# A change to a kernel

A Trainium2 kernel in raw Bass. Each change is traced through the code before it is run; then its result is given, and at the end why.

## The inputs

From the reference program:

~~~python
D_MODEL = 1024
BATCH = 1
SEQ = 512
DEPTH = 2
N_MIXERS = 2
N_MLA_LAYERS = (DEPTH + 1) // 2
N_DIFF_LAYERS = DEPTH // 2
MLA_NOPE = 128
MLA_ROPE = 64
MLA_V = 128
MLA_HEADS = D_MODEL // MLA_V
MLA_Q_LORA = 384
MLA_KV_LORA = 256
MLA_ROPE_THETA = 10000.0
DIFF_HEAD_DIM = 64
DIFF_HEADS = D_MODEL // (2 * DIFF_HEAD_DIM)
DIFF_ROT_DIM = DIFF_HEAD_DIM // 4
ROPE_THETA = 500000.0
D_FF = 4 * D_MODEL
Q_BLOCK = 128
DEEPNORM_ALPHA = (2 * DEPTH) ** 0.25
DEEPNORM_BETA = (8 * DEPTH) ** -0.25
LN_EPS = 1e-5
RMS_EPS = 1e-6
CHUNK = 64
FOX_HEADS = 8
FOX_HEAD_DIM = D_MODEL // FOX_HEADS
RET_HEADS = 4
RET_QK_DIM = D_MODEL // RET_HEADS
RET_V_DIM = 2 * D_MODEL // RET_HEADS
D_FF_2 = -(-8 * D_MODEL // (3 * 256)) * 256
ROPE_BASE = 10000.0
EPS = 1e-6
N_FOX_LAYERS = (DEPTH + 1) // 2
N_RET_LAYERS = DEPTH // 2
_drawn_inputs = setup_inputs
def setup_inputs(seed=0):
    out = dict(first_inputs(seed))
    for name, value in second_inputs(seed + 1).items():
        if name != "x":
            out[name + "_2"] = value
    return out
def setup_inputs(seed=0):
    import zlib
    import numpy as np
    out = dict(_drawn_inputs(seed))
    spreads = {}
    factors = {'mla_q_norm': 8.0,
     'mla_kv_norm': 8.0,
     'diff_lambda_q2': 8.0,
     'diff_subln': 5.651,
     'final_norm_2': 23.687,
     'norm_ffn_2': 2.692,
     'norm_mix_2': 2.89}
    for name, (base, spread) in spreads.items():
        noise = np.random.default_rng([zlib.crc32(name.encode()), seed]).standard_normal(out[name].shape)
        drawn = base * np.exp(spread * noise) if base else spread * noise
        out[name] = __import__('jax').numpy.asarray(drawn.astype(out[name].dtype))
    for name, factor in factors.items():
        out[name] = (out[name] * factor).astype(out[name].dtype)
    return out
~~~

## The kernel

This version passes the check below. Parts that the changes do not touch are left out, as marked.

~~~python
import math
from contextlib import ExitStack
import concourse.bass as bass
import numpy as np
from concourse import mybir
F32 = mybir.dt.float32
F32R = mybir.dt.float32r
I32 = mybir.dt.int32
ACT = mybir.ActivationFunctionType
ALU = mybir.AluOpType
AX = mybir.AxisListType.X
P = 128
T = 512
TT = T // P
D = 1024
KC = D // P
PAIRS = 4
NOPE, ROPE, MV = 128, 64, 128
# ... lines 19 to 23 left out
RH, RDK, RDV = 4, 256, 512
# ... lines 25 to 47 left out
def score_tiles(t):
    tiles = []
    for bank, places in DIFF_SCORES if t == "diff" else PLAIN_SCORES:
        end = len(tiles) + len(places)
        tiles += [(q, n, bank, at, end) for q, n, at in places]
    return tiles
def query_tiles(t):
    counts = {}
    for n, (q, *_) in enumerate(score_tiles(t)):
        counts[q] = n + 1
    return sorted(counts.items(), key=lambda x: x[1])
LAST_BANKS = (4, 5, 6, 7, 0, 1, 2, 3)
def output_banks(t, p):
    if p == PAIRS - 1:
        return LAST_BANKS
# ... lines 63 to 65 left out
TAIL = [(0, n) for n in range(4)] + [(1, n) for n in range(4)] + [(0, n) for n in range(4, 8)] + [(1, n) for n in range(4, 8)]
TAIL_BANK = {x: (4, 5, 6, 7, 0, 1, 2, 3, 0, 1, 2, 3, 0, 1, 2, 3)[n] for n, x in enumerate(TAIL)}
TAIL_COUNT = {x: n + 1 for n, x in enumerate(TAIL)}
def tiles_complete(groups):
    return [KC * (groups - 2) + TAIL_COUNT[1, 2 * tile + 1] for tile in range(TT)]
def rows_complete(groups):
# ... lines 72 to 77 stand in the diff
    return 3 if head == HEADS - 1 else 7
def query_bank(t, p, j):
    if t == "mla":
        return (5, 4)[j] if p == 0 else 5
    return (0, 1)[j] if p == 0 else (5, 6)[j]
# ... lines 83 to 86 left out
def value_bank(t, p, half):
    if t == "mla":
        return (2, 3)[half] if p == 0 else (6, 5)[half]
    return (7, 5)[half] if p == 0 else (5, 6)[half]
def rotated_bank(p):
    return 1 if p == 0 else 5
def along(i, counts):
    counts = list(counts)
# ... lines 95 to 97 left out
    step = counts[1] - counts[0]
    assert counts == [counts[0] + step * n for n in range(len(counts))] and counts[0] > 0
    return i * step + counts[0] if step else counts[0]
def plan():
    units, blocks = [], []
    def unit(name, dmas=1):
        units.append((name, dmas))
    def done(name, *parts):
        blocks.extend((name, x) for x in parts)
# ... lines 107 to 134 left out
    def swiglu(t):
        for g in range(G2 + 1):
            if g < G2:
                unit(f"{t}.g{g}"), done(f"{t}.g{g}", 0, 1)
                unit(f"{t}.u{g}"), done(f"{t}.u{g}", 0, 1)
            if g:
                unit(f"{t}.d{g - 1}")
            if 0 < g < G2 - 1:
                done(f"{t}.d{g - 1}", *range(KC))
# ... lines 144 to 149 left out
    for h in range(RH + 1):
        if h < RH:
            for x in "qk":
                unit(f"ret.{x}{h}"), done(f"ret.{x}{h}", 0, 1)
            for x in "vg":
                for part in range(2):
# ... lines 156 to 162 stand in the diff
NU = len(UNITS)
INDEX = {name: n for n, (name, _) in enumerate(UNITS)}
BLOCK = {b: n + 1 for n, b in enumerate(BLOCKS)}
UNIT_DONE = {}
for (_name, _), _n in BLOCK.items():
    UNIT_DONE[_name] = max(_n, UNIT_DONE.get(_name, 0))
LANDED, _sum = [], [0, 0]
for _n, (_name, _dmas) in enumerate(UNITS):
# ... lines 171 to 173 left out
ONCE_PER_HEAD = {"q_in": HEADS, "k_in": HEADS, "o_hi": HEADS, "o_lo": HEADS, "row_rec": TT * HEADS, "values": HEADS,
                 "turned": 3 * HEADS, "turned_in": 3 * HEADS, "probs": TT * HEADS, "v_in": TT * PAIRS, "acc": KC * PAIRS}
SHARED = [
    ("layernorm", ("ln0", "ln1", "ln2", "ln3"),
     {"mean": TT, "centered": TT, "sq": TT, "std": TT, "rstd": TT, "done": TT}),
    ("input", ("mla", "ffn0", "diff", "ffn1", "fox", "sw0", "ret", "sw1"), {"h_hi": KC, "h_lo": KC}),
    ("input", ("ffn0", "diff", "ffn1", "fox", "sw0", "ret", "sw1"), {"h_turned": KC}),
    ("rms", ("fox", "sw0", "ret", "sw1", "out"), {"sq": TT, "std": TT, "rstd": TT, "normed": TT}),
    ("relu_mlp", ("ffn0", "ffn1"), {"relu": 2 * G1, "squared": 2 * G1, "a_hi": 2 * G1, "a_lo": 2 * G1, "acc": KC * G1}),
    ("swiglu", ("sw0", "sw1"), {"silu": 2 * G2, "prod": 2 * G2, "a_hi": 2 * G2, "a_lo": 2 * G2, "acc": KC * G2}),
# ... lines 184 to 199 left out
def after(names, by=1):
    return [UNITS[INDEX[n] + by][0] for n in names]
# ... lines 202 to 204 left out
def memory(nc, ctx, dram):
    def sb(name, shape, dt=F32):
        return ctx.enter_context(nc.sbuf_tensor(name, shape, dt))
# ... lines 208 to 214 left out
    def upto(name, n):
        return sem(name), n + COUNTED.get(name, (name, 0))[1]
    m.sem, m.upto = sem, upto
    m.bank = [ctx.enter_context(nc.psum_tensor(f"bank{n}", [P, 512], F32)) for n in range(8)]
# ... lines 219 to 221 left out
    m.act_hi, m.act_lo = sb("act_hi", [P, 7, T], F32R), sb("act_lo", [P, 7, T], F32R)
    tok = sb("tokbuf", [P, KC * T])
    m.sq = tok[:, :].rearrange("p (k t) -> p k t", k=KC)
    m.normed = tok[:, 0:2 * D].rearrange("p (t d) -> p t d", t=2)
# ... lines 226 to 231 left out
    def view(at, n, a=None):
# ... lines 233 to 269 left out
    at = ROWS[name][0] + n
    return m.cols[:, at:at + 1]
def weight(m, names, width, kc):
    s = slot(names)
    return tuple(w[:, s, 0:width].rearrange("p (k n) -> p k n", k=kc) for w in (m.w_hi, m.w_lo))
def sp_program(m, sp):
    d, s = m.dram, m.sem
    def raw(names, at, width, kc=None):
# ... lines 278 to 286 left out
    def rows(w, first, n, c0=0, c1=D):
# ... lines 288 to 300 left out
    for name, (at, n) in ROWS.items():
# ... lines 302 to 398 left out
    def beside_sw1():
        sp.wait_ge(*m.upto("sw1_normed", TT))
# ... lines 401 to 405 left out
    def ret_head(hs, i=None):
        at = (lambda first, width: along(i, [first + width * h for h in hs]) if i is not None else first + width * hs[0])
# ... lines 408 to 414 left out
    def ret_out(hs, i=None):
        for half in range(2):
            names = [f"ret.o{half}{h}" for h in hs]
            first = i * 4 if i is not None else 4 * hs[0]
# ... lines 419 to 425 left out
    for name, part, first in (("v10", 1, 2 * D), ("g00", 0, 4 * D), ("g10", 1, 4 * D)):
# ... lines 427 to 455 left out
def pe_weights(m, pe, names, i=None):
    pe.wait_ge(*m.upto("w_lo_ready", along(i, [INDEX[n] + 1 for n in names])))
def pe_features(m, out, w, c0, x, kc):
    mm = m.nc.tensor.matmul
    for k in range(kc):
        hi, lo = w[0][:, k, c0:c0 + P], w[1][:, k, c0:c0 + P]
        mm(out, hi, x[0][:, k, :], start=k == 0, stop=False)
        mm(out, hi, x[1][:, k, :], start=False, stop=False)
        last = mm(out, lo, x[0][:, k, :], start=False, stop=k == kc - 1)
    last.then_inc(m.sem("blocks_done"), 1)
def pe_tokens(m, out, w, x, kc, t, n=256, c0=0):
    mm = m.nc.tensor.matmul
    for k in range(kc):
        hi, lo = x[0][:, k, t * P:(t + 1) * P], x[1][:, k, t * P:(t + 1) * P]
        mm(out, hi, w[0][:, k, c0:c0 + n], start=k == 0, stop=False)
        mm(out, hi, w[1][:, k, c0:c0 + n], start=False, stop=False)
        last = mm(out, lo, w[0][:, k, c0:c0 + n], start=False, stop=k == kc - 1)
    return last
def pe_first_blocks(m, pe, t, blocks):
    mm = m.nc.tensor.matmul
# ... lines 476 to 480 left out
    for k in range(KC):
        pe.wait_ge(*m.upto(f"{t}_h_lo", k + 1))
        for out, w, c0 in blocks:
            last = mm(out, w[0][:, k, c0:c0 + P], m.h_lo[:, k, :], start=False, stop=k == KC - 1)
            if k == KC - 1:
                last.then_inc(m.sem("blocks_done"), 1)
def pe_input_turn(m, pe, t, made, source, half):
    s, b, nc = m.sem, m.bank, m.nc
    pe.wait_ge(*m.upto(made, 2 * half + 2))
    if half:
        pe.wait_ge(*m.upto(f"{t}_h_lo", 4))
    for j in range(4):
        for k in (2 * j, 2 * j + 1):
            for tile in (2 * half, 2 * half + 1):
                at = 256 * (k % 2) + P * (tile % 2)
                last = nc.tensor.transpose(b[4 + j][:, at:at + P], source(tile)[:, k * P:(k + 1) * P], m.ident)
        last.then_inc(s(f"{t}_h_turned"), 1)
def pe_input(m, pe, t, made, source, added, count, unit, turned=False):
    s, b, nc = m.sem, m.bank, m.nc
    mm = nc.tensor.matmul
    for half in range(2):
        if half or not turned:
            pe_input_turn(m, pe, t, made, source, half)
        pe_weights(m, pe, [unit])
        pe.wait_ge(*m.upto(added, count - 2))
        w, cols = weight(m, [unit], 2048, KC), slice(256 * half, 256 * half + 256)
        for j in range(2):
            for k in range(KC):
                if j == 0 and k % 2 == 0:
                    pe.wait_ge(*m.upto(f"{t}_h_hi", 4 * half + k // 2 + 1))
                    pe.wait_ge(*m.upto(f"{t}_h_lo", 4 * half + k // 2 + 1))
                hi, lo = w[0][:, k, j * P:(j + 1) * P], w[1][:, k, j * P:(j + 1) * P]
                mm(b[j][:, cols], hi, m.h_hi[:, k, cols], start=k == 0, stop=False)
                mm(b[j][:, cols], hi, m.h_lo[:, k, cols], start=False, stop=False)
                last = mm(b[j][:, cols], lo, m.h_hi[:, k, cols], start=False, stop=k == KC - 1)
            if half:
                last.then_inc(s("blocks_done"), 1)
def pe_last_groups(m, pe, t, groups, beside):
    names = [f"{t}.d{groups - 2}", f"{t}.d{groups - 1}"]
    base = KC * (groups - 2)
    for which, n in TAIL:
        at = 2 * ((groups - 2 + which) % 2)
# ... lines 523 to 531 left out
        pe_tokens(m, m.bank[TAIL_BANK[which, n]][:, :], weight(m, [names[which]], 2048, 2),
                  (m.act_hi[:, at:at + 2, :], m.act_lo[:, at:at + 2, :]), 2, n // 2, 512, 512 * (n % 2)).then_inc(m.sem("blocks_done"), 1)
# ... lines 534 to 539 left out
        last = m.nc.tensor.matmul(out[:, t:t + 1], squares[:, t * P:(t + 1) * P], m.ones[:, 0:1], start=True, stop=True)
# ... lines 541 to 543 left out
        last = m.nc.tensor.matmul(out[:, t * P:(t + 1) * P], m.ones[:, :], m.diag[:, t, :], start=True, stop=True)
    return last
def pe_start(m, pe):
# ... lines 547 to 566 left out
    for n, (first, summed) in enumerate(((0, 1), (2, 3))):
        pe.wait_ge(*m.upto("lat_sq_summed", summed))
        pe_sums(m, m.sq[:, first, :], b[n][:, 0:TT]).then_inc(s("lat_sums"), 1)
# ... lines 570 to 576 left out
        for kb in kbs:
# ... lines 578 to 582 left out
def pe_values(m, pe, t, head, out):
    s, mm = m.sem, m.nc.tensor.matmul
# ... lines 585 to 593 left out
    for n, kb in enumerate((0, 1, 3, 2)):
        pe.wait_ge(*m.upto(f"{t}_turned_in", 3 * head + (1, 2, 2, 3)[n]))
        w = T - kb * P
        last = mm(out[:, kb * P:T], m.v[:, kb, j * P:(j + 1) * P], m.turned[:, TURNED[kb]:TURNED[kb] + w],
                  start=n == 0, stop=n == 3, skip_group_check=True)
    last.then_inc(s(f"{t}_values"), 1)
def pe_scores(m, pe, t, head):
    s, b, mm = m.sem, m.bank, m.nc.tensor.matmul
    p, j = head // 2, head % 2
    first = 2 if head == 0 and t != "mla" else head + 1
    pe.wait_ge(*m.upto(f"{t}_q_in", first))
    pe.wait_ge(*m.upto(f"{t}_k_in", first))
# ... lines 606 to 614 left out
    if t == "diff":
        places = {(q, n): (bank, at) for q, n, bank, at, _ in score_tiles("diff")}
        for q, n in DIFF_ISSUE:
            bank, at = places[q, n]
            w, half = (q + 1) * P, slice(64 * n, 64 * n + 64)
# ... lines 620 to 624 left out
    for q in range(TT):
# ... lines 626 to 629 left out
        if t == "mla":
            half = slice(ROPE * j, ROPE * j + ROPE)
# ... lines 632 to 635 left out
def pe_output(m, pe, t, p, ns, heads=(0, 1)):
    s, b, mm = m.sem, m.bank, m.nc.tensor.matmul
    w = weight(m, [f"{t}.o{p}"], 2048, 2)
    banks, at = output_banks(t, p), output_slot(p)
    for n in ns:
        out, cols = b[banks[n % len(banks)]][:, :], slice(512 * (n % 2), 512 * (n % 2) + 512)
        for j in heads:
            hi, lo = (a[:, at + j, n // 2 * P:n // 2 * P + P] for a in (m.act_hi, m.act_lo))
# ... lines 644 to 648 left out
        if 1 in heads:
            last.then_inc(s("blocks_done"), 1)
def pe_pairs(m, pe, t, before_q=None):
    s, b, mm = m.sem, m.bank, m.nc.tensor.matmul
# ... lines 653 to 659 left out
    def unit(x, p):
        return [f"mla.p{p}" if t == "mla" else f"{t}.{x}{p}"]
    def parts(x, p):
        sl = slot(unit(x, p))
        at, n, k = (0, 1152, 3) if x == "q" else (1152, 1024, 2)
# ... lines 665 to 697 left out
    def values(p, tile):
        out = b[value_bank(t, p, tile // 2)][:, 256 * (tile % 2):256 * (tile % 2) + 256]
        if t == "mla":
            if p and tile == 0:
                wait("k_in", 2 * p + 2)
            elif p and tile == 2:
                wait("pe_scaled", p + 1)
            w = tuple(a.rearrange("p k (j n) -> p k j n", j=2)[:, :, :, NOPE:NOPE + MV] for a in parts("k", p))
            for k in range(2):
                hi, lo = (a[:, k, tile * P:(tile + 1) * P] for a in kv_lat)
                mm(out, hi, w[0][:, k], start=k == 0, stop=False)
                mm(out, hi, w[1][:, k], start=False, stop=False)
                last = mm(out, lo, w[0][:, k], start=False, stop=k == 1)
            last.then_inc(s("blocks_done"), 1)
            return
        if tile == 0:
            pe_weights(m, pe, unit("v", p))
        if tile == 0 and p:
            wait("k_in", 2 * p + 1)
        elif tile == 2:
            wait("k_in", 2 * p + 2 if p else 1)
        pe_tokens(m, out, weight(m, unit("v", p), 2048, KC), h, KC, tile).then_inc(s("blocks_done"), 1)
    def head_values(head):
# ... lines 721 to 724 left out
        elif 0 < head < HEADS - 1:
            wait("o_lo", head)
# ... lines 727 to 735 left out
    def output(p, ns):
        if 0 in ns:
            pe_weights(m, pe, [f"{t}.o{p}"])
            wait("v_in", TT * min(p + 2, PAIRS))
            wait("o_lo", 2 * p + 2)
# ... lines 741 to 785 left out
    def attend_last():
# ... lines 787 to 797 left out
        wait("o_lo", 2 * p + 1), wait("acc", KC * p)
# ... lines 799 to 804 left out
        wait("o_lo", 2 * p + 2)
# ... lines 806 to 811 left out
def pe_fox_gates(m, pe):
    s, b, mm, nc = m.sem, m.bank, m.nc.tensor.matmul, m.nc
# ... lines 814 to 832 left out
def pe_relu_mlp(m, pe, t, beside):
# ... lines 834 to 841 left out
    def down(gs, i=None):
        names = [f"{t}.d{g}" for g in gs]
        at = 2 * (gs[0] % 2)
        pe_weights(m, pe, names, i)
        pe.wait_ge(*m.upto(f"{t}_a_lo", along(i, [2 * g + 2 for g in gs])))
        for n in range(KC):
            if n >= 4 or gs[0]:
                pe.wait_ge(*m.upto(f"{t}_acc", along(i, [KC * g + n - 3 for g in gs])))
            pe_tokens(m, b[4 + n % 4][:, :], weight(m, names, 2048, 2),
                      (m.act_hi[:, at:at + 2, :], m.act_lo[:, at:at + 2, :]), 2, n // 2, 512, 512 * (n % 2))\
                .then_inc(m.sem("blocks_done"), 1)
# ... lines 853 to 862 left out
def pe_swiglu(m, pe, t, beside):
# ... lines 864 to 872 left out
    def down(gs, i=None):
        names = [f"{t}.d{g}" for g in gs]
        at = 2 * (gs[0] % 2)
        pe_weights(m, pe, names, i)
        pe.wait_ge(*m.upto(f"{t}_a_lo", along(i, [2 * g + 2 for g in gs])))
        for n in range(KC):
            if n >= 4 or gs[0]:
                pe.wait_ge(*m.upto(f"{t}_acc", along(i, [KC * g + n - 3 for g in gs])))
            pe_tokens(m, b[4 + n % 4][:, :], weight(m, names, 2048, 2),
                      (m.act_hi[:, at:at + 2, :], m.act_lo[:, at:at + 2, :]), 2, n // 2, 512, 512 * (n % 2))\
                .then_inc(m.sem("blocks_done"), 1)
# ... lines 884 to 889 left out
    with pe.Fori(0, (G2 - 3) // 2) as i:
        for e in range(2):
            gs = range(2 + e, G2 - 1, 2)
            for x in "gu":
                for j in range(2):
                    wide(x, gs, i, j)
            down(range(1 + e, G2 - 2, 2), i)
    for x in "gu":
# ... lines 898 to 907 stand in the diff
        def left_before(sem, per, more):
            pe.wait_ge(*m.upto(f"ret_{sem}", along(i, [per * (x - 1) + more for x in hs])))
        def features(x, j):
            names = [f"ret.{x}{n}" for n in hs]
            if j == 0:
                pe_weights(m, pe, names, i)
            if x == "k" and not first:
                left("q_in", 2, j + 1)
            elif not first:
                left_before("g_in", TT, TT)
            bank = b[2 + j] if first and x == "k" else b[j]
            pe_features(m, bank[:, :], weight(m, names, 2048, KC), j * P, h, KC)
        def tokens(x, part):
            names = [f"ret.{x}{part}{n}" for n in hs]
            pe_weights(m, pe, names, i)
            w = weight(m, names, 2048, 4)
            for t in range(TT):
                if part == 0 and x == "g":
                    left("v_in", TT, t + 1)
                elif part == 0 and t < 2:
                    left("q_in" if first else "k_in", 2, t + 1)
                elif part == 0 and hs[0] > 1:
                    pe.wait_ge(*m.upto("ret_acc", along(i, [KC * (n - 2) + KC for n in hs])))
                for k in range(4):
                    hi, lo = (a[:, 4 * part + k, t * P:(t + 1) * P] for a in h)
                    out = b[(0, 1, 6, 7)[t]][:, :]
                    mm(out, hi, w[0][:, k, :], start=part == 0 and k == 0, stop=False)
                    mm(out, hi, w[1][:, k, :], start=False, stop=False)
                    last = mm(out, lo, w[0][:, k, :], start=False, stop=part == 1 and k == 3)
                last.then_inc(s("blocks_done"), 1)
        def scores():
# ... lines 939 to 945 stand in the diff
                              start=j == 0, stop=j == 1)
                last.then_inc(s("ret_scores"), 1)
        def values():
# ... lines 949 to 955 stand in the diff
                    last = mm(b[2 + q][:, :], m.ra[:, at:at + P], m.rv[:, kb, :], start=kb == 0, stop=kb == q)
                last.then_inc(s("ret_values"), 1)
        def turn():
            left_before("gated", TT, TT)
            for c in range(4):
                for q in range(TT):
                    last = nc.tensor.transpose(b[2 + c][:, q * P:(q + 1) * P], m.ry[:, q, c * P:(c + 1) * P], m.ident)
                last.then_inc(s("ret_turned"), 1)
        def output():
            left_before("o_lo", 4, 4)
            for half in range(2):
# ... lines 967 to 998 stand in the diff
    def turn(t, made, source):
        return lambda: pe_input_turn(m, pe, t, made, source, 0)
    pe_start(m, pe)
    pe_pairs(m, pe, "mla")
    pe_input(m, pe, "ffn0", "ln0_done", residual, "mla_acc", KC * PAIRS, "ffn0.u0")
    pe_relu_mlp(m, pe, "ffn0", turn("diff", "ln1_done", residual))
    pe_pairs(m, pe, "diff", lambda: pe_input(m, pe, "diff", "ln1_done", residual, "ffn0_acc", KC * G1, "diff.q0", True))
    pe_input(m, pe, "ffn1", "ln2_done", residual, "diff_acc", KC * PAIRS, "ffn1.u0")
    pe_relu_mlp(m, pe, "ffn1", turn("fox", "fox_normed", normed))
    pe_pairs(m, pe, "fox", lambda: pe_input(m, pe, "fox", "fox_normed", normed, "ffn1_acc", KC * G1, "fox.q0", True))
# ... lines 1009 to 1016 stand in the diff
    width = SLOT if names[0].startswith("mla.p") else 2048
    act.wait_ge(*m.upto(f"w_landed{sl}", along(i, [LANDED[INDEX[n]] for n in names])))
    if n0 >= 2:
        act.wait_ge(*m.upto("blocks_done", along(i, [UNIT_DONE[UNITS[INDEX[n] - 2][0]] for n in names])))
    m.nc.scalar.activation(m.w_hi[:, sl, 0:width], m.w_raw[:, sl, 0:width], ACT.Copy).then_inc(m.sem("w_hi_ready"), 1)
def act_rope(m, act, t, steps):
    s, run = m.sem, m.nc.scalar.activation
# ... lines 1024 to 1030 left out
def act_start(m, act):
    s, b, run = m.sem, m.bank, m.nc.scalar.activation
    act_split(m, act, ["kv"])
    for k in range(KC):
        act.wait_ge(*m.upto("x_turned", k + 1))
        run(m.h_hi[:, k, :], b[k][:, :], ACT.Copy).then_inc(s("mla_h_hi"), 1)
    act_split(m, act, ["pe"])
    act.wait_ge(*m.upto("cols_turned", 1))
    run(m.cols[:, :], b[7][:, 0:NROWS], ACT.Copy).then_inc(s("cols_in"), 1)
    act_rope(m, act, "mla", ROPE_STEPS)
    act_split(m, act, ["cq"])
    def latent(n, bank, name, part, gain, at):
        act.wait_ge(*m.upto("blocks_done", BLOCK[name, part]))
        if n == 0:
            act.wait_ge(*m.upto("cols_in", 1))
        run(m.act_hi[:, n, :], bank[:, :], ACT.Copy, scale=col(m, gain, at)).then_inc(s("lat_hi"), 1)
# ... lines 1047 to 1057 left out
    for n, (bank, rows) in enumerate(((b[0], m.rb[:, :]), (b[1], m.rb_q))):
        act.wait_ge(*m.upto("lat_spread", n + 1))
        run(rows, bank[:, :], ACT.Copy).then_inc(s("lat_rows"), 1)
def act_high(m, act, t, half):
    for j in range(4):
        act.wait_ge(*m.upto(f"{t}_h_turned", 4 * half + j + 1))
        m.nc.scalar.activation(m.h_hi[:, 2 * j:2 * j + 2, 256 * half:256 * half + 256],
                               m.bank[4 + j][:, :].rearrange("p (k t) -> p k t", k=2), ACT.Copy).then_inc(m.sem(f"{t}_h_hi"), 1)
def act_std(m, act, t, tile, eps, bias=0.0):
    s, run = m.sem, m.nc.scalar.activation
# ... lines 1068 to 1087 left out
def act_rms(m, act, t, added, complete, first, second):
    def scale(tile):
        act.wait_ge(*m.upto(added, complete[tile]))
        act_std(m, act, t, tile, 1)
    scale(0), scale(1)
    if first:
        act_split(m, act, [first])
    scale(2)
    act_high(m, act, t, 0)
    scale(3)
    act_split(m, act, [second])
    act_high(m, act, t, 1)
def act_pairs(m, act, t):
    s, b, run = m.sem, m.bank, m.nc.scalar.activation
# ... lines 1102 to 1108 left out
    def turned(head):
        for n, w in enumerate((512, 512, 256)):
            act.wait_ge(*m.upto(f"{t}_turned", 3 * head + n + 1))
            run(m.turned[:, 512 * n:512 * n + w], b[n][:, 0:w], ACT.Copy).then_inc(s(f"{t}_turned_in"), 1)
    def head_out(head):
# ... lines 1114 to 1125 left out
        else:
            run(m.act_hi[:, output_slot(head // 2) + head % 2, :], out[:, :], ACT.Copy).then_inc(s(f"{t}_o_hi"), 1)
# ... lines 1128 to 1132 left out
    def values(p, half):
        names = [f"mla.p{p}" if t == "mla" else f"{t}.v{p}"]
        for tile in (2 * half, 2 * half + 1):
            part = tile | 1
            act.wait_ge(*m.upto("blocks_done", BLOCK[names[0], f"v{part}" if t == "mla" else part]))
            src = b[value_bank(t, p, half)][:, 256 * (tile % 2):256 * (tile % 2) + 256]
            scale = m.rcol[:, tile:tile + 1] if t == "mla" else 1.0
            run(m.v[:, tile, :], src, ACT.Copy, scale=scale).then_inc(s(f"{t}_v_in"), 1)
    def split(name):
        act_split(m, act, [name])
# ... lines 1143 to 1198 left out
    s, b, run = m.sem, m.bank, m.nc.scalar.activation
# ... lines 1200 to 1204 left out
    run(e, e, ACT.Exp, scale=-1.0).then_inc(s("fox_gate_steps"), 1)
# ... lines 1206 to 1208 left out
def act_fox_sums(m, act):
    s, run = m.sem, m.nc.scalar.activation
    act.wait_ge(*m.upto("fox_c_turned", 1))
    act.wait_ge(*m.upto("fox_c_clear", 1))
    run(m.c_rows[0:8, :], m.bank[0][0:8, :], ACT.Copy, scale=-1.0).then_inc(s("fox_c_high"), 1)
    act.wait_ge(*m.upto("sel_in", 16))
    run(m.sel_r[0:64, :, :], m.sel[0:64, :, :], ACT.Copy).then_inc(s("fox_sel"), 1)
def act_relu_mlp(m, act, t):
    s, b, run = m.sem, m.bank, m.nc.scalar.activation
    def up(gs, i=None):
# ... lines 1219 to 1221 left out
        for j in range(2):
            act.wait_ge(*m.upto("blocks_done", block_done(i, names, j)))
# ... lines 1224 to 1227 left out
            run(m.act_hi[:, 2 * (gs[0] % 2) + j, :], m.relu[:, j, :], ACT.Square).then_inc(s(f"{t}_a_hi"), 1)
# ... lines 1229 to 1242 left out
def act_swiglu(m, act, t):
    s, b, run = m.sem, m.bank, m.nc.scalar.activation
    def gate(gs, i=None):
        if gs[0]:
            act_split(m, act, after([f"{t}.g{g}" for g in gs]), i)
        for j in range(2):
            act.wait_ge(*m.upto("blocks_done", block_done(i, [f"{t}.g{g}" for g in gs], j)))
# ... lines 1250 to 1252 left out
    def up(gs, i=None):
        act_split(m, act, after([f"{t}.u{g}" for g in gs]), i)
        for j in range(2):
            act.wait_ge(*m.upto(f"{t}_prod", along(i, [2 * g + j + 1 for g in gs])))
            run(m.act_hi[:, 2 * (gs[0] % 2) + j, :], m.prod[:, j, :], ACT.Copy).then_inc(s(f"{t}_a_hi"), 1)
    def down(gs, i=None):
        act_split(m, act, after([f"{t}.d{g}" for g in gs]), i)
    gate([0]), up([0])
    gate([1]), up([1]), down([0])
    with act.Fori(0, (G2 - 3) // 2) as i:
        for e in range(2):
            gs = range(2 + e, G2 - 1, 2)
            gate(gs, i), up(gs, i), down(range(1 + e, G2 - 2, 2), i)
# ... lines 1266 to 1272 stand in the diff
            act_split(m, act, names, i)
        if project:
            if hs[0]:
                split([f"ret.k{n}" for n in hs])
            split([f"ret.v0{n}" for n in hs])
        if attend:
            left_before("y_mean", TT, TT)
            run(m.y_std[:, :], m.y_mean[:, :, 1], ACT.Sqrt, bias=m.eps[:, 1:2]).then_inc(s("ret_y_std"), 1)
            left_before("y_shift", 1, 1)
# ... lines 1282 to 1293 stand in the diff
                    names = [f"ret.{x}{part}{n}" for n in hs]
                    if (x, part) != ("v", 0):
                        split(after(names))
                if x == "g" and attend:
                    left_before("gated", TT, TT)
                for t in range(TT):
# ... lines 1300 to 1312 stand in the diff
        act.wait_ge(*m.upto("sw1_acc", tiles_complete(G2)[tile]))
        act_std(m, act, "out", tile, 1)
def act_program(m, act):
    s = m.sem
    act_start(m, act)
# ... lines 1318 to 1321 left out
    run = m.nc.scalar.activation
# ... lines 1323 to 1327 left out
    act.wait_ge(*m.upto("wf_in", 32))
    run(m.wf_hi[:, :, :], m.wf[:, :, :], ACT.Copy).then_inc(s("fox_wf_hi"), 1)
    act_layernorm(m, act, "ln3", "fox", "fox.q0", "fox.k0")
    act_pairs(m, act, "fox")
    act_rms(m, act, "sw0", "fox_acc", rows_complete(PAIRS), None, "sw0.u0")
# ... lines 1333 to 1339 stand in the diff
def dve_rope(m, dve, t, n_in):
    s, v = m.sem, m.nc.vector
    c = 2 * (t == "diff")
    step = [0]
    def done(ins):
        ins.then_inc(s(f"{t}_rope_steps"), 1)
        step[0] += 1
        if step[0] < ROPE_STEPS:
            dve.wait_ge(*m.upto(f"{t}_rope_steps", step[0]))
    dve.wait_ge(*m.upto("pos_in", 16 * n_in))
    dve.wait_ge(*m.upto("consts_in", 16))
    done(v.tensor_copy(m.ang, m.pos.bitcast(I32)))
    done(v.tensor_scalar(m.ang, m.ang, m.rope_cols[:, c:c + 1], None, ALU.mult))
    done(v.tensor_scalar(m.turns, m.ang, 1 / (2 * math.pi), ROUND, ALU.mult, ALU.add))
    done(v.tensor_scalar(m.turns, m.turns, -ROUND, None, ALU.add))
    for part in TWO_PI:
        done(v.scalar_tensor_tensor(out=m.ang, in0=m.turns, scalar=-part, in1=m.ang, op0=ALU.mult, op1=ALU.add))
    done(v.tensor_scalar(m.ang, m.ang, -3.1415925, 3.1415925, ALU.max, ALU.min))
# ... lines 1358 to 1372 left out
def dve_start(m, dve):
# ... lines 1374 to 1377 left out
    for k in range(KC):
        dve.wait_ge(*m.upto("mla_h_hi", k + 1))
        v.tensor_tensor(m.h_lo[:, k, :], b[k][:, :], m.h_hi[:, k, :].bitcast(F32), ALU.subtract).then_inc(s("mla_h_lo"), 1)
    dve_rope(m, dve, "mla", 1)
    def latent(n, bank, gain, at):
        dve.wait_ge(*m.upto("lat_sq", n + 1))
        v.scalar_tensor_tensor(out=m.act_lo[:, n, :], in0=bank[:, :], scalar=col(m, gain, at), in1=m.act_hi[:, n, :].bitcast(F32),
                               op0=ALU.mult, op1=ALU.subtract).then_inc(s("lat_lo"), 1)
# ... lines 1386 to 1392 left out
    dve.wait_ge(*m.upto("blocks_done", BLOCK["pe", 0]))
# ... lines 1394 to 1401 left out
        at = TT * n
# ... lines 1403 to 1409 left out
def residual_block(m, t, n):
    tile, half = (n % TT, n // TT) if t == "ret" else (n // 2, n % 2)
    return m.x[:, tile, 512 * half:512 * half + 512]
def dve_add_block(m, dve, t, n, bank, names, part, i, steps, first, sums=False, before=None):
    s, v = m.sem, m.nc.vector
    x = residual_block(m, t, n)
    dve.wait_ge(*m.upto("blocks_done", block_done(i, names, part)))
    if not first:
        dve.wait_ge(*m.upto(f"{t}_acc", before or along(i, [KC * (g - 1) + n + 1 for g in steps])))
    if sums:
        v.scalar_tensor_tensor(out=x, in0=x, scalar=1.0, in1=bank[:, :], op0=ALU.mult, op1=ALU.add,
                               accum_out=m.x_sum[:, n:n + 1]).then_inc(s(f"{t}_acc"), 1)
    elif first and t in POST_NORMED:
        v.scalar_tensor_tensor(out=x, in0=x, scalar=ALPHA, in1=bank[:, :], op0=ALU.mult, op1=ALU.add).then_inc(s(f"{t}_acc"), 1)
    else:
        v.tensor_tensor(x, x, bank[:, :], ALU.add).then_inc(s(f"{t}_acc"), 1)
def dve_low(m, dve, t, half):
    for j in range(4):
        dve.wait_ge(*m.upto(f"{t}_h_hi", 4 * half + j + 1))
        hi, lo = (h[:, 2 * j:2 * j + 2, 256 * half:256 * half + 256] for h in (m.h_hi, m.h_lo))
# ... lines 1430 to 1447 left out
        at = slice(2 * tile, 2 * tile + 1), slice(2 * tile + 1, 2 * tile + 2)
# ... lines 1449 to 1477 left out
def dve_pairs(m, dve, t, end):
# ... lines 1479 to 1481 left out
        for nth, (q, n, bank, at, _) in enumerate(score_tiles(t)):
# ... lines 1483 to 1491 left out
    def normalize(head, nths=range(TT)):
        for nth in nths:
# ... lines 1494 to 1498 left out
            if t == "diff":
# ... lines 1500 to 1505 left out
                if nth == TT - 1:
                    first = m.row_sum[:, :].rearrange("p (q n) -> p q n", n=2)[:, :, 0]
# ... lines 1508 to 1511 left out
    def take(x, p, j):
        name = f"mla.p{p}" if t == "mla" else f"{t}.{x}{p}"
        dve.wait_ge(*m.upto("blocks_done", BLOCK[name, f"{x}{j}" if t == "mla" else j]))
        bank = b[(query_bank if x == "q" else key_bank)(t, p, j)]
# ... lines 1516 to 1543 left out
    def take_rotated(p):
        dve.wait_ge(*m.upto("blocks_done", BLOCK[f"mla.p{p}", "pe"]))
# ... lines 1546 to 1559 left out
    def head_low(head):
        dve.wait_ge(*m.upto(f"{t}_o_hi", head + 1))
        at, out = output_slot(head // 2) + head % 2, b[values_bank(head)]
        if t == "diff":
            v.scalar_tensor_tensor(out=m.act_lo[:, at, :], in0=out[:, :], scalar=m.lam[:, 6:7], in1=m.act_hi[:, at, :].bitcast(F32),
                                   op0=ALU.mult, op1=ALU.subtract).then_inc(s("diff_o_lo"), 1)
        else:
            v.tensor_tensor(m.act_lo[:, at, :], out[:, :], m.act_hi[:, at, :].bitcast(F32), ALU.subtract).then_inc(s(f"{t}_o_lo"), 1)
# ... lines 1568 to 1618 left out
def dve_fox_gates(m, dve, take):
# ... lines 1620 to 1629 left out
    v.scalar_tensor_tensor(out=e, in0=u, scalar=-1.0, in1=e, op0=ALU.add, op1=ALU.subtract).then_inc(s("fox_log1p"), 1)
# ... lines 1631 to 1634 left out
    v.scalar_tensor_tensor(out=log_f, in0=z, scalar=0.0, in1=ln, op0=ALU.min, op1=ALU.subtract).then_inc(s("fox_log1p"), 1)
# ... lines 1636 to 1642 left out
    v.scalar_tensor_tensor(out=m.c_rows[32:40, :], in0=b[0][0:8, :], scalar=-1.0, in1=m.c_rows[0:8, :].bitcast(F32),
                           op0=ALU.mult, op1=ALU.subtract).then_inc(s("fox_c_low"), 1)
def dve_lambda(m, dve):
# ... lines 1646 to 1654 left out
    v.tensor_tensor(m.lam[:, 4:5], m.lam[:, 2:3], m.lam[:, 3:4], ALU.subtract).then_inc(s("lam_steps"), 1)
# ... lines 1656 to 1661 left out
        def add(n):
            before = base + TAIL_COUNT[0, n] if which else base - KC + n + 1
            dve_add_block(m, dve, t, n, m.bank[TAIL_BANK[which, n]], [f"{t}.d{groups - 2 + which}"], n, None, None, False, sums and which == 1, before)
        return add
    return adder(0), adder(1)
def dve_relu_mlp(m, dve, t, norm, end):
    s, b, v = m.sem, m.bank, m.nc.vector
    def up(gs, i=None):
        for j in range(2):
# ... lines 1671 to 1675 left out
            v.tensor_tensor(m.act_lo[:, at, :], m.square[:, j, :], m.act_hi[:, at, :].bitcast(F32), ALU.subtract).then_inc(s(f"{t}_a_lo"), 1)
# ... lines 1677 to 1698 left out
def dve_swiglu(m, dve, t, end):
    s, b, v = m.sem, m.bank, m.nc.vector
    def up(gs, i=None):
        at = 2 * (gs[0] % 2)
        for j in range(2):
            dve.wait_ge(*m.upto("blocks_done", block_done(i, [f"{t}.u{g}" for g in gs], j)))
# ... lines 1705 to 1710 left out
            v.tensor_tensor(m.act_lo[:, at + j, :], m.prod[:, j, :], m.act_hi[:, at + j, :].bitcast(F32), ALU.subtract)\
                .then_inc(s(f"{t}_a_lo"), 1)
    def down(gs, i=None):
        for n in range(KC):
            dve_add_block(m, dve, t, n, b[4 + n % 4], [f"{t}.d{g}" for g in gs], n, i, gs, gs[0] == 0)
    def last_groups():
# ... lines 1717 to 1719 left out
        end(adds[1], lambda n: adds[0](4 + n))
    up([0]), up([1]), down([0])
    with dve.Fori(0, (G2 - 3) // 2) as i:
        for e in range(2):
            gs = range(2 + e, G2 - 1, 2)
            up(gs, i), down(range(1 + e, G2 - 2, 2), i)
    up([G2 - 1])
# ... lines 1727 to 1733 stand in the diff
            out, scale = (m.q, 1.0) if x == "q" else (m.k, RET_SCALE)
            t = [m.rtmp[:, n, :] for n in range(4)]
            steps = s(f"ret_{x}_steps")
            def before(n):
                dve.wait_ge(steps, along(i, [3 * h + n for h in hs]))
            if x == "k":
                dve.wait_ge(*m.upto("ret_q_roped", along(i, [h + 1 for h in hs])))
            elif hs[0]:
                dve.wait_ge(*m.upto("ret_k_roped", along(i, hs)))
            for j in range(2):
                dve.wait_ge(*m.upto("blocks_done", block_done(i, [f"ret.{x}{h}" for h in hs], j)))
                bank = b[2 + j] if hs[0] == 0 and x == "k" else b[j]
# ... lines 1746 to 1748 left out
            dve.wait_ge(*m.upto(f"ret_{x}_in", along(i, [2 * h + 2 for h in hs])))
            before(2)
            v.tensor_tensor(out[:, 0, :], t[0], t[3], ALU.subtract).then_inc(steps, 1)
            v.tensor_tensor(out[:, 1, :], t[2], t[1], ALU.add).then_inc(s(f"ret_{x}_roped"), 1)
            before(3)
        if attend:
            head = along(i, [h - 1 for h in hs]) if hs[0] > 1 else hs[0] - 1
            for n, kb in enumerate((0, 1, 3, 2)):
                bank, at = TURN_AT[kb]
                w = T - kb * P
# ... lines 1759 to 1768 stand in the diff
                v.bn_stats(m.y_stats[:, q, :], b[2 + q][:, :]).then_inc(s("ret_y_stats"), 1)
            left_before("y_stats", TT, TT)
            v.memset(m.y_shift[:, :], 0.0).then_inc(s("ret_y_cleared"), 1)
            for q in range(TT):
                v.bn_aggr(m.y_mean[:, q, :], m.y_stats[:, q, :]).then_inc(s("ret_y_mean"), 1)
            left_before("y_std", 1, 1)
            v.reciprocal(m.y_rstd[:, :], m.y_std[:, :]).then_inc(s("ret_y_rstd"), 1)
# ... lines 1776 to 1805 stand in the diff
        dve_rms_tile(m, dve, "out", tile, m.x[:, tile, :], 5)
    add(0), add(1), scale(0), held(0), held(1), scale(1), held(2), held(3), add(2), scale(2), add(3), scale(3)
def dve_program(m, dve):
    dve_start(m, dve)
    def layernorm(n, t, to):
        return lambda add, complete, held: dve_layernorm(m, dve, add, f"{t}_acc", complete, f"ln{n}", n + 1, to, held)
# ... lines 1812 to 1823 left out
    m.nc.vector.tensor_tensor(m.wf_lo[:, :, :], m.wf[:, :, :], m.wf_hi[:, :, :].bitcast(F32), ALU.subtract).then_inc(m.sem("fox_wf_lo"), 1)
    dve_pairs(m, dve, "fox", lambda add, _, held: dve_rms(m, dve, whole_tile(add), "sw0", 2, held))
    dve_swiglu(m, dve, "sw0", lambda add, held: dve_rms(m, dve, whole_tile(add), "ret", 3, held))
    dve_retention(m, dve, lambda add: dve_rms(m, dve, add, "sw1", 4, lambda n: None))
    dve_swiglu(m, dve, "sw1", lambda add, held: dve_end(m, dve, whole_tile(add), held))
def two_blocks(nc, dram):
    with ExitStack() as ctx:
        m = memory(nc, ctx, dram)
        block = ctx.enter_context(nc.Block())
# ... lines 1833 to 1848 left out
    at = np.arange(P)
# ... lines 1850 to 1886 left out
~~~

## The check

Each version is built for the chip and then run in the instruction-level simulator with its race detector on. The run must end, and the outputs must be finite and agree with the reference within bounds. A version can fail by a data race, a semaphore race, a deadlock, NaN or inf, wrong values, a read of memory that it has not written, or a refusal by the build. The simulator fills memory that was never written with NaN and refuses most reads of bytes that still belong to an earlier tile. The race detector takes semaphore waits and drains, with what follows from them, as order. Queue order serves between TensorE's matmuls and transposes, except in the row-tile case below; on another engine it does not order a compute instruction's write after an earlier compute instruction's read, whatever the distance. It also counts as data races, when nothing orders them, two engines on one PSUM bank and 32-partition quadrant, reads included; two matmuls from different row tiles of one tiling mode into one bank and quadrant; and two Pool instructions in which different Q7 cores both read or both write the same 16 partitions, the cores being counted from each operand's start partition. A wait on an engine's compute instruction covers its earlier compute instructions. Most reads of SBUF or PSUM bytes last written under another tensor's name are refused, padding included.

## Change 1, to the kernel above

~~~diff
--- before.py
+++ after.py
@@ -72,6 +72,11 @@
     return [KC * (groups - 1) + 2 * tile + 2 for tile in range(TT)]
 def halves_complete(groups):
     return [KC * (groups - 1) + TT + tile + 1 for tile in range(TT)]
+RET_TAIL = [(0, 0), (0, 1), (0, 2), (1, 0), (1, 1), (0, 3), (1, 2), (1, 3)]
+RET_COMPLETE = [RET_TAIL.index((1, tile)) + 1 for tile in range(TT)]
+RET_BANKS = (0, 1, 6, 7)
+RET_SLOTS = (4, 5, 6, 0)
+RET_LAST_BANKS = (6, 7, 4, 5, 0, 1, 2, 3)
 def output_slot(p):
     return 0 if p == PAIRS - 1 else 5
 def values_bank(head):
@@ -156,7 +161,11 @@
                     unit(f"ret.{x}{part}{h}"), done(f"ret.{x}{part}{h}", *range(TT))
         if h:
             for half in range(2):
-                unit(f"ret.o{half}{h - 1}"), done(f"ret.o{half}{h - 1}", *range(4))
+                unit(f"ret.o{half}{h - 1}")
+                if h < RH:
+                    done(f"ret.o{half}{h - 1}", *range(4))
+    for half, tile in RET_TAIL:
+        done(f"ret.o{half}{RH - 1}", tile)
     swiglu("sw1")
     return units, blocks
 UNITS, BLOCKS = plan()
@@ -898,10 +907,10 @@
         for j in range(2):
             wide(x, [G2 - 1], None, j)
     pe_last_groups(m, pe, t, G2, beside)
-def pe_retention(m, pe):
+def pe_retention(m, pe, beside):
     s, b, mm, nc = m.sem, m.bank, m.nc.tensor.matmul, m.nc
     h = (m.h_hi, m.h_lo)
-    def step(i, hs, project, attend):
+    def step(i, hs, project, attend, write=True):
         first = hs[0] == 0
         def left(sem, per, more):
             pe.wait_ge(*m.upto(f"ret_{sem}", along(i, [per * x + more for x in hs])))
@@ -939,7 +948,7 @@
             left_before("k_roped", 1, 1)
             for kb in (0, 1, 3, 2):
                 bank, at = TURN_AT[kb]
-                if kb == 2 and hs[0] > 1:
+                if kb == 2 and project and hs[0] > 1:
                     pe.wait_ge(*m.upto("ret_acc", along(i, [KC * (n - 2) + 5 for n in hs])))
                 for j in range(2):
                     last = mm(b[2 + bank][:, at:at + T - kb * P], m.k[:, j, kb * P:(kb + 1) * P], m.q[:, j, kb * P:T],
@@ -949,7 +958,7 @@
             left_before("decayed", TT, TT)
             left_before("v_in", TT, TT)
             for q in range(TT):
-                if q == 3 and hs[0] > 1:
+                if q == 3 and project and hs[0] > 1:
                     pe.wait_ge(*m.upto("ret_acc", along(i, [KC * (n - 2) + 6 for n in hs])))
                 for kb in range(q + 1):
                     at = TURNED[kb] + (q - kb) * P
@@ -967,32 +976,70 @@
                 names = [f"ret.o{half}{n - 1}" for n in hs]
                 pe_weights(m, pe, names, i)
                 for n in range(4):
-                    if half and project:
+                    if half:
                         left_before("acc", KC, n + 1)
-                    elif n >= 2 and project:
+                    elif n >= 2:
                         left("g_in", TT, n + 1)
-                    bank = b[4 + n] if project else b[LAST_BANKS[4 * half + n]]
-                    pe_tokens(m, bank[:, :], weight(m, names, 2048, 4), (m.act_hi[:, 0:4, :], m.act_lo[:, 0:4, :]), 4, n, 512)\
+                    pe_tokens(m, b[4 + n][:, :], weight(m, names, 2048, 4), (m.act_hi[:, 0:4, :], m.act_lo[:, 0:4, :]), 4, n, 512)\
                         .then_inc(s("blocks_done"), 1)
+        def held(half, tiles):
+            h = RH - 2
+            name = f"ret.o{half}{h}"
+            if 0 in tiles:
+                pe_weights(m, pe, [name])
+            for n in tiles:
+                if half:
+                    pe.wait_ge(*m.upto("ret_acc", KC * h + n + 1))
+                else:
+                    pe.wait_ge(*m.upto("ret_g_in", TT * (RH - 1) + n + 1))
+                pe_tokens(m, b[RET_BANKS[n]][:, :], weight(m, [name], 2048, 4), (m.act_hi[:, 0:4, :], m.act_lo[:, 0:4, :]), 4, n, 512)\
+                    .then_inc(s("blocks_done"), 1)
+        def last_output():
+            h = RH - 1
+            for n, (half, tile) in enumerate(RET_TAIL):
+                name = f"ret.o{half}{h}"
+                if tile == 0:
+                    pe_weights(m, pe, [name])
+                if n < 2:
+                    pe.wait_ge(*m.upto("ret_acc", KC * (h - 1) + 7 + n))
+                w, out = weight(m, [name], 2048, 4), b[RET_LAST_BANKS[n]][:, :]
+                for k in range(4):
+                    if n == 0:
+                        pe.wait_ge(*m.upto("ret_o_lo", 4 * h + k + 1))
+                    hi, lo = (a[:, RET_SLOTS[k], tile * P:(tile + 1) * P] for a in (m.act_hi, m.act_lo))
+                    mm(out, hi, w[0][:, k, :], start=k == 0, stop=False)
+                    mm(out, hi, w[1][:, k, :], start=False, stop=False)
+                    last = mm(out, lo, w[0][:, k, :], start=False, stop=k == 3)
+                last.then_inc(s("blocks_done"), 1)
+                if n == len(RET_TAIL) - 2:
+                    beside()
+        if not project:
+            left_before("o_lo", 4, 0)
+            scores()
+            held(0, (0, 1))
+            values()
+            held(0, (2, 3)), held(1, (0, 1))
+            turn()
+            held(1, (2, 3))
+            last_output()
+            return
         if attend:
             scores()
-        if project and not first:
+        if not first:
             features("q", 0), features("q", 1)
         if attend:
             values()
-        if project:
-            features("k", 0), features("k", 1)
+        features("k", 0), features("k", 1)
         if attend:
             turn()
-        if project:
-            for x in "vg":
-                tokens(x, 0), tokens(x, 1)
-        if attend:
+        for x in "vg":
+            tokens(x, 0), tokens(x, 1)
+        if attend and write:
             output()
     step(None, [0], True, False)
     step(None, [1], True, True)
-    with pe.Fori(0, RH - 2) as i:
-        step(i, list(range(2, RH)), True, True)
+    step(None, [2], True, True)
+    step(None, [3], True, True, False)
     step(None, [RH], False, True)
 def pe_program(m, pe):
     residual, normed = residual_tile(m), normed_tile(m)
@@ -1009,8 +1056,8 @@
     pe_input(m, pe, "sw0", "sw0_normed", normed, "fox_acc", KC * PAIRS, "sw0.g0")
     pe_swiglu(m, pe, "sw0", turn("ret", "ret_normed", normed))
     pe_input(m, pe, "ret", "ret_normed", normed, "sw0_acc", KC * G2, "ret.q0", True)
-    pe_retention(m, pe)
-    pe_input(m, pe, "sw1", "sw1_normed", normed, "ret_acc", KC * RH, "sw1.g0")
+    pe_retention(m, pe, lambda: pe_input_turn(m, pe, "sw1", "sw1_normed", normed, 0))
+    pe_input(m, pe, "sw1", "sw1_normed", normed, "ret_acc", KC * RH, "sw1.g0", True)
     pe_swiglu(m, pe, "sw1", lambda: None)
 def act_split(m, act, names, i=None):
     n0, sl = INDEX[names[0]], slot(names)
@@ -1266,7 +1313,7 @@
     gate([G2 - 1]), up([G2 - 1]), down([G2 - 2])
 def act_retention(m, act):
     s, b, run = m.sem, m.bank, m.nc.scalar.activation
-    def step(i, hs, project, attend):
+    def step(i, hs, project, attend, write=True):
         def left_before(sem, per, more):
             act.wait_ge(*m.upto(f"ret_{sem}", along(i, [per * (x - 1) + more for x in hs])))
         def split(names):
@@ -1282,12 +1329,13 @@
             for q in range(TT):
                 run(m.ry[:, q, :], b[2 + q][:, :], ACT.Identity, scale=m.y_rstd[:, q:q + 1], bias=m.y_shift[:, q:q + 1])\
                     .then_inc(s("ret_y_normed"), 1)
-        if project:
-            split([f"ret.v1{n}" for n in hs])
+        split([f"ret.v1{n}" for n in hs] if project else [f"ret.o0{RH - 1}"])
         if attend:
             for c in range(4):
                 left_before("turned", 4, c + 1)
-                run(m.act_hi[:, c, :], b[2 + c][:, :], ACT.Copy).then_inc(s("ret_o_hi"), 1)
+                if c == 3 and not project:
+                    act.wait_ge(*m.upto("blocks_done", UNIT_DONE[f"ret.o1{RH - 2}"]))
+                run(m.act_hi[:, c if project else RET_SLOTS[c], :], b[2 + c][:, :], ACT.Copy).then_inc(s("ret_o_hi"), 1)
         if project:
             for x in "vg":
                 for part in range(2):
@@ -1300,13 +1348,16 @@
                     act.wait_ge(*m.upto("blocks_done", block_done(i, names, t)))
                     run((m.rv if x == "v" else m.rg)[:, t, :], b[(0, 1, 6, 7)[t]][:, :], ACT.Copy if x == "v" else ACT.Silu)\
                         .then_inc(s(f"ret_{x}_in"), 1)
-        if attend:
-            for half in range(2):
-                split(after([f"ret.o{half}{n - 1}" for n in hs]))
+        if attend and project:
+            split(after([f"ret.o0{n - 1}" for n in hs]))
+            if write:
+                split(after([f"ret.o1{n - 1}" for n in hs]))
+        if not project:
+            split([f"ret.o1{RH - 1}"])
     step(None, [0], True, False)
     step(None, [1], True, True)
-    with act.Fori(0, RH - 2) as i:
-        step(i, list(range(2, RH)), True, True)
+    step(None, [2], True, True)
+    step(None, [3], True, True, False)
     step(None, [RH], False, True)
 def act_end(m, act):
     for tile in range(TT):
@@ -1333,7 +1384,7 @@
     act_swiglu(m, act, "sw0")
     act_rms(m, act, "ret", "sw0_acc", tiles_complete(G2), "ret.q0", "ret.k0")
     act_retention(m, act)
-    act_rms(m, act, "sw1", "ret_acc", halves_complete(RH), None, "sw1.u0")
+    act_rms(m, act, "sw1", "ret_acc", [KC * (RH - 1) + n for n in RET_COMPLETE], "sw1.g0", "sw1.u0")
     act_swiglu(m, act, "sw1")
     act_end(m, act)
 ROPE_STEPS = 8
@@ -1727,7 +1778,7 @@
     last_groups()
 def dve_retention(m, dve, end):
     s, b, v = m.sem, m.bank, m.nc.vector
-    def step(i, hs, project, attend):
+    def step(i, hs, project, attend, write=True):
         def left_before(sem, per, more):
             dve.wait_ge(*m.upto(f"ret_{sem}", along(i, [per * (x - 1) + more for x in hs])))
         def take(x):
@@ -1759,10 +1810,18 @@
                 left_before("scores", TT, (1, 3, 3, 4)[n])
                 decay = m.decay[:, bass.ds(head, 1), 0:w] if i is not None else m.decay[:, head, 0:w]
                 v.tensor_tensor(m.ra[:, TURNED[kb]:TURNED[kb] + w], b[2 + bank][:, at:at + w], decay, ALU.mult).then_inc(s("ret_decayed"), 1)
+        def held(n):
+            h = RH - 2
+            dve_add_block(m, dve, "ret", n, b[RET_BANKS[n % 4]], [f"ret.o{n // 4}{h}"], n % 4, None, [h], False)
+        def low(c, at):
+            left_before("o_hi", 4, c + 1)
+            v.tensor_tensor(m.act_lo[:, at, :], b[2 + c][:, :], m.act_hi[:, at, :].bitcast(F32), ALU.subtract).then_inc(s("ret_o_lo"), 1)
         if project:
             if hs[0] == 0:
                 dve.wait_ge(*m.upto("ret_tables_in", 32))
             take("q")
+        else:
+            held(0), held(1)
         if attend:
             for q in range(TT):
                 left_before("values", TT, q + 1)
@@ -1776,30 +1835,41 @@
             left_before("y_rstd", 1, 1)
             v.scalar_tensor_tensor(out=m.y_shift[:, :], in0=m.y_mean[:, :, 0], scalar=-1.0, in1=m.y_rstd[:, :], op0=ALU.mult, op1=ALU.mult)\
                 .then_inc(s("ret_y_shift"), 1)
+            if not project:
+                held(2), held(3)
             left_before("g_in", TT, TT)
             for q in range(TT):
                 left_before("y_normed", TT, q + 1)
                 v.tensor_tensor(m.ry[:, q, :], m.ry[:, q, :], m.rg[:, q, :], ALU.mult).then_inc(s("ret_gated"), 1)
         if project:
             take("k")
-        if attend:
-            for c in range(4):
-                left_before("o_hi", 4, c + 1)
-                v.tensor_tensor(m.act_lo[:, c, :], b[2 + c][:, :], m.act_hi[:, c, :].bitcast(F32), ALU.subtract).then_inc(s("ret_o_lo"), 1)
-            def add(n):
-                bank = b[4 + n % 4] if project else b[LAST_BANKS[n]]
-                dve_add_block(m, dve, "ret", n, bank, [f"ret.o{n // 4}{h - 1}" for h in hs], n % 4, i, [h - 1 for h in hs], hs[0] == 1)
-            if project:
+            if attend:
+                for c in range(4):
+                    low(c, c)
+            if attend and write:
                 for n in range(KC):
-                    add(n)
-            else:
-                for n in range(TT):
-                    add(n)
-                end(lambda tile: add(TT + tile))
+                    dve_add_block(m, dve, "ret", n, b[4 + n % 4], [f"ret.o{n // 4}{h - 1}" for h in hs], n % 4, i, [h - 1 for h in hs], hs[0] == 1)
+            return
+        held(4), held(5)
+        for c in range(3):
+            low(c, RET_SLOTS[c])
+        held(6)
+        low(3, RET_SLOTS[3])
+        held(7)
+        def add(n):
+            half, tile = RET_TAIL[n]
+            block = TT * half + tile
+            dve_add_block(m, dve, "ret", block, b[RET_LAST_BANKS[n]], [f"ret.o{half}{RH - 1}"], tile, None, None, False, False, KC * (RH - 2) + block + 1)
+        done = [0]
+        def add_upto(tile):
+            for n in range(done[0], RET_COMPLETE[tile]):
+                add(n)
+            done[0] = RET_COMPLETE[tile]
+        end(add_upto)
     step(None, [0], True, False)
     step(None, [1], True, True)
-    with dve.Fori(0, RH - 2) as i:
-        step(i, list(range(2, RH)), True, True)
+    step(None, [2], True, True)
+    step(None, [3], True, True, False)
     step(None, [RH], False, True)
 def dve_end(m, dve, add, held):
     def scale(tile):
~~~

### Trace

1. Hunks in order.
 - `RET_TAIL`, `RET_COMPLETE`, `RET_BANKS`, `RET_SLOTS` and `RET_LAST_BANKS` are added.
 - The plan lists head 3's output blocks in `RET_TAIL` order; units are unchanged.
 - PE: `step` gains `write`. Two scores/values waits apply only when projecting. The output loses its non-project form. `held` (head 2, banks 0,1,6,7), `last_output` (banks 6,7,4,5,0,1,2,3) and a special last step are added. The Fori becomes steps [2] and [3].
 - PE program: the first `sw1` turn moves inside retention, and `pe_input` gets `True`.
 - ACT: o03 and o13 splits are placed anew, and `act_hi` slots are 4,5,6,0 in the last step. `act_rms` takes new counts and splits `sw1.g0`.
 - DVE: `held`, `low`, tail adds and `add_upto`.

2. Block numbering. At h=3 the plan lists q3, k3, v, g, then o02 0..3 and o12 0..3. h=4 adds two units without blocks, and the eight tail blocks follow. PE in step [3] issues q, k, v, g only. The last step then issues `held(0,(0,1))`, `held(0,(2,3))`, `held(1,(0,1))`, `held(1,(2,3))`, then `for n, (half, tile) in enumerate(RET_TAIL)`. The orders match one for one.

3. Weight splits. Units near the end are g03, g13, o02, o12, o03, o13, sw1.g0, sw1.u0. Step [3] splits o02 by `after` of g13 and o12 by `after([f"ret.o0{n - 1}"...])`. The last step splits o03, then o13; `act_rms` splits sw1.g0, then sw1.u0. None is missing or doubled. Step [2] still splits q3 as the unit after o11. Each split waits on the unit two before it: o12 on g13, o03 on o02, o13 on o12, sw1.g0 on o03. `UNIT_DONE` takes a maximum, so o03 counts until (0,3), the sixth tail block, which is its last reader although o13 begins at the fourth.

4. Unrolled steps. With `i` None the counts are the plain single values. Step [3]: `kb == 2` waits acc 8+5=13, q==3 waits 14, tokens into banks 6,7 wait 16. Step [2] wrote head 1, so acc reaches 16. The DVE `head` is `along(None, [2])` for step [3] and 3 for the last step. `along`'s None branch is left out, but steps [1] and [RH] already called it so.

5. Start of the last PE step. Do scores overwrite banks 2..4 while the previous turn is being read? `left_before("o_lo", 4, 0)` is 12, which is step [3]'s last `low`, and that waited on `o_hi`. It also proves `act_hi`/`act_lo` slots 0..3 complete for `held`. The dropped acc waits for banks 4 and 5 protected against earlier outputs; step [3] issues none, and acc 16 was already waited on by its tokens. Closed.

6. `held` banks. Half 0: bank 0 waits g_in 13, bank 1 14, bank 6 15, bank 7 16, exactly ACT's reads of head 3's g tiles. Half 1 waits acc 16+n+1 = 17..20, the DVE adds that read these banks. Values and turn use banks 2..5, disjoint. The turn waits gated 16, which follows ACT's y_normed reads and the bn_stats reads.

7. Can the engines wait in a circle?
 - DVE: decays; held 0,1 (blocks o02 0,1, issued after scores); bn_stats (values follow held 0,1 on PE); held 2,3 (o02 2,3 follow values); gated; held 4,5 (o12 0,1 wait acc 17,18, already given); low 0..2; held 6; low 3; held 7.
 - PE: the turn needs gated, which precedes held 4. `held(1,(2,3))` needs acc 19,20, given before gated.
 - ACT: y_normed, split o03 (needs o02 finished, issued before the turn), copies 0..2, then copy 3 waits for o12 finished, which PE issues after the turn with needs already met.
 - `low(3)` waits that copy; held 7 follows. PE's tail waits acc 23 at n=0 and 24 at n=1. No cycle.

8. Operand slots. Head 2 occupies 0..3, head 3 goes to 4,5,6,0. Slot 0 could be overwritten under `held` matmuls. ACT waits `UNIT_DONE["ret.o12"]` before c=3, and DVE's low write waits o_hi 16, which follows from that. `act_hi` has 7 slots. `last_output` reads `RET_SLOTS[k]` after o_lo 12+k+1, the same mapping as `low(c, RET_SLOTS[c])`.

9. Tail banks. n=0, bank 6: held(6), acc 23. n=1, bank 7: held(7), acc 24. n=2,3 in banks 4,5 were read by low 2,3; o_lo 16 was waited on at n=0. n=4,5 in banks 0,1 were read by held 4,5, before acc 23. n=6,7 in banks 2,3 were read by low 0,1. All ordered. One full-bank group at a time fits the zero region that the Trainium skill's PSUM page describes.

10. Residual counts. `held(n)` waits acc 8+n+1, the head 1 write of the same block. Tail adds pass `KC * (RH - 2) + block + 1` = 16+block+1, the head 2 write. `residual_block` maps block to tile n%4, half n//4, and `block = TT * half + tile` agrees. The totals are 24 and 32.

11. RMS counts. (1,tile) stands at indices 3,4,6,7, so `RET_COMPLETE` = 4,5,7,8, and the (0,tile) entries precede at 0,1,2,5. ACT waits 28,29,31,32; `add_upto` performs exactly those adds.

12. `beside` after n=6. It waits sw1_normed 2, needing tiles 0 and 1, hence tail blocks 0..4, already issued. ACT's sw1.g0 split needs block n=5 and scale(2) needs n=6, both issued before. The transposes overwrite banks 4..7, whose last readers are adds 0..3; normed 2 covers them. The body of `dve_rms` is left out. An add(3) before the second normed tile would hang; the visible `dve_end` order puts add(3) last, and add_upto(2) needs only n=6. No printed line shows the bad order.

13. `pe_input` with `True` then waits acc 30, freeing banks 0 and 1 (n=4,5). Its second turn waits normed 4 and h_lo 4. SP's `beside_sw1` waits sw1_normed 4. Could the later sw1.g0 split hang on that? The old ACT order split sw1.g0 before any sw1 norm, so its load had to be issued ahead of that wait; the plan's unit order is unchanged.

14. Weighing. No fault is found in order, counts or banks. The riskiest new access is ACT's write of slot 0 under head 2's held output, closed by `act.wait_ge(*m.upto("blocks_done", UNIT_DONE[f"ret.o1{RH - 2}"]))`. What remains is the unseen order inside `dve_rms` around `beside`, a possible deadlock. The forecast is a pass.

Verdict before the run: it passes the check (chance of passing: 84 in 100).

### Result

The version passed the check. It also gave the right result on a Trainium2 chip.

## Why change 1 passed

A near version failed with a data race:

~~~text
PsumBankConflict: PSUM bank conflict (core 0): PE WRITE(bank2) and the earlier DVE READ(bank2) both use PSUM bank 2, partitions 0-31, and nothing orders them: the earlier instruction is DVE instruction #1608 and engine PE is only synchronized with DVE instructions through #1607.
Prior Instruction I-14770 : DVE TensorTensor wait:S[ret_o_hi]>=9 out=[dt.float32r@act_lo_set:[[3584, 128], [1, 512]]] in=[dt.float32@bank2_set:[[512, 128], [1, 512]], dt.float32@act_hi_set:[[3584, 128], [1, 512]]] op=AluOpType.subtract  update:S[ret_o_lo]++1
[cut]
~~~

From that version to this one:

~~~diff
--- before.py
+++ after.py
@@ -77,4 +77,5 @@
 RET_BANKS = (0, 1, 6, 7)
 RET_SLOTS = (4, 5, 6, 0)
+RET_LAST_BANKS = (6, 7, 4, 5, 0, 1, 2, 3)
 def output_slot(p):
     return 0 if p == PAIRS - 1 else 5
@@ -1000,10 +1001,10 @@
                 if tile == 0:
                     pe_weights(m, pe, [name])
-                if n == 2:
-                    pe.wait_ge(*m.upto("ret_acc", KC * h))
-                w, out = weight(m, [name], 2048, 4), b[LAST_BANKS[n]][:, :]
+                if n < 2:
+                    pe.wait_ge(*m.upto("ret_acc", KC * (h - 1) + 7 + n))
+                w, out = weight(m, [name], 2048, 4), b[RET_LAST_BANKS[n]][:, :]
                 for k in range(4):
                     if n == 0:
-                        pe.wait_ge(*m.upto("ret_o_lo", 4 * h + (k + 1 if k else 2)))
+                        pe.wait_ge(*m.upto("ret_o_lo", 4 * h + k + 1))
                     hi, lo = (a[:, RET_SLOTS[k], tile * P:(tile + 1) * P] for a in (m.act_hi, m.act_lo))
                     mm(out, hi, w[0][:, k, :], start=k == 0, stop=False)
@@ -1014,4 +1015,5 @@
                     beside()
         if not project:
+            left_before("o_lo", 4, 0)
             scores()
             held(0, (0, 1))
@@ -1858,5 +1860,5 @@
             half, tile = RET_TAIL[n]
             block = TT * half + tile
-            dve_add_block(m, dve, "ret", block, b[LAST_BANKS[n]], [f"ret.o{half}{RH - 1}"], tile, None, None, False, False, KC * (RH - 2) + block + 1)
+            dve_add_block(m, dve, "ret", block, b[RET_LAST_BANKS[n]], [f"ret.o{half}{RH - 1}"], tile, None, None, False, False, KC * (RH - 2) + block + 1)
         done = [0]
         def add_upto(tile):
~~~

The easiest place to break is between head 2's `low` and the last step's `scores()`.

Step [3] runs with `write=False`, so `output()` and its `left_before("o_lo", 4, 4)` are gone. DVE runs `take("k")` first and only then `low(c, c)`, which reads banks 2 to 5. The `left_before("k_roped", 1, 1)` in `scores()` therefore covers nothing of those reads.

The version holds by `left_before("o_lo", 4, 0)`: with hs = [4] it waits for 4·3+0 = 12. Steps [1], [2] and [3] give `ret_o_lo` 4 each, so 12 is head 2's `low(3, 3)`, and DVE's earlier ones are covered with it.

The near version lacked that line. Its message names a DVE subtract on bank 2 waiting `S[ret_o_hi]>=9`. In step [3] that is 4·2+0+1, so `low(0, 0)`. PE was synchronized only through #1607, one DVE instruction short. That one is likely the last of `take("k")`, and the PE write likely belongs to the last step's `scores()`; the message names neither.

The deciding rule, two engines on one PSUM bank and quadrant without order, comes from the check and the message. The Trainium skill's PSUM page calls such overlap a hardware collision. The near version on a chip: not run.

The trace in hindsight. The forecast was right. Step 5 decided it: it asked whether the last scores overwrite banks still being read, and closed it with `left_before("o_lo", 4, 0)` = 12, the very line the near version lacked. 

Recounted and holding: acc waits 13, 14 and 16 in step [3], g_in 13 to 16, acc 17 to 20 for `held`, 23 and 24 for the tail, and RMS counts 28, 29, 31 and 32.

Step 4 leaned on `along` with `i` None, and step 12 on the left-out body of `dve_rms`. The result settles step 12's open doubt: no hang arose around `beside`.

To carry over. When a step stops issuing its output and the waits go with it, check that the next PE write to each PSUM bank still waits for the last DVE read there, and that the semaphore used is incremented after that read, as `ret_o_lo` is and `ret_k_roped` is not.
